# A change to a kernel

A Trainium2 kernel in Tile. Each change is traced through the code before it is run; then its result is given, and at the end why.

## The inputs

From the reference program:

~~~python
D_MODEL = 1024
BATCH = 1
SEQ = 512
DEPTH = 1
M_HEADS = 4
M_HEAD_DIM = 256
M_WIDTH = M_HEADS * M_HEAD_DIM
M_CHUNK = 64
CONV_WIDTH = 4
N_HEADS = 8
N_KV_GROUPS = 2
N_HPG = N_HEADS // N_KV_GROUPS
N_HEAD_DIM = 64
N_WIDTH = N_HEADS * N_HEAD_DIM
N_KV_WIDTH = N_KV_GROUPS * N_HEAD_DIM
CMP_BLOCK = 32
CMP_STRIDE = 16
CMP_HIDDEN = 128
SEL_BLOCK = 64
SEL_TOPK = 16
WINDOW = 512
Q_BLOCK = 128
ROPE_THETA = 500000.0
ROPE_DIM = N_HEAD_DIM // 4
NORM_EPS = 1e-6
NEG = -1e30
FORCE = 1e9
IN_SPLITS = (
    ("m_q", M_WIDTH), ("m_k", M_WIDTH), ("m_v", M_WIDTH), ("m_o", M_WIDTH), ("m_z", M_WIDTH),
    ("m_i", M_HEADS), ("m_f", M_HEADS),
    ("n_q", N_WIDTH), ("n_kc", N_KV_WIDTH), ("n_vc", N_KV_WIDTH),
    ("n_ks", N_KV_WIDTH), ("n_vs", N_KV_WIDTH), ("n_kw", N_KV_WIDTH), ("n_vw", N_KV_WIDTH),
    ("n_g", 3 * N_HEADS), ("n_z", N_WIDTH),
    ("g_a", D_MODEL), ("g_b", D_MODEL),
)
IN_WIDTH = sum(w for _, w in IN_SPLITS)
~~~

The reference program's inputs, by name, type and shape:

~~~text
x: float32 [1, 512, 1024]
positions: int32 [1, 512]
norm_g: float32 [1, 1024]
w_in: float32 [1, 1024, 8992]
conv_q_w: float32 [1, 4, 1024]
conv_q_b: float32 [1, 1024]
conv_k_w: float32 [1, 4, 1024]
conv_k_b: float32 [1, 1024]
b_igate: float32 [1, 4]
b_fgate: float32 [1, 4]
mh_norm_g: float32 [1, 1024]
cmp_pos_k: float32 [1, 32, 64]
cmp_w1_k: float32 [1, 2048, 128]
cmp_w2_k: float32 [1, 128, 64]
cmp_pos_v: float32 [1, 32, 64]
cmp_w1_v: float32 [1, 2048, 128]
cmp_w2_v: float32 [1, 128, 64]
b_nsa_gate: float32 [1, 24]
w_branch_a: float32 [1, 1024, 1024]
w_branch_b: float32 [1, 512, 1024]
w_out: float32 [1, 1024, 1024]
final_norm_g: float32 [1024]
~~~

## The kernel

This version passes the check below. Parts that the changes do not touch are left out, as marked.

~~~python
from collections import deque
import numpy as np
import concourse.bacc as _bacc
import concourse.bass as bass
import concourse.tile as tile
from concourse import mybir
from concourse._compat import with_exitstack
from concourse.bass_utils import run_bass_kernel_spmd
F32 = mybir.dt.float32
F32R = mybir.dt.float32r
I32 = mybir.dt.int32
AF = mybir.ActivationFunctionType
OP = mybir.AluOpType
AX = mybir.AxisListType.X
T = 512
D = 1024
NT = T // 128
ND = D // 128
EPS = 1e-6
BIG = 1e30
NEGINF = -3.0e38
FILL = 3
START_FILL = 12
LAG = 3
NORM_FILL = 30
MQ, MK, MV, MO, MZ, MI = 0, 1024, 2048, 3072, 4096, 5120
NQ, NKC, NVC, NKS, NVS, NKW, NVW = 5128, 5640, 5768, 5896, 6024, 6152, 6280
NG, NZ, GA, GB = 6408, 6432, 6944, 7968
NCMP = 31
CI, CTRI, CROT, CCAUS, CDM, CCM, CC01, CINV, CEND = np.cumsum(
    [0, 128, 128, 128, 512, 128, 128, 128, 8]
).tolist()
def _constants():
    c = np.zeros((128, CEND), np.float32)
    p = np.arange(128)
    c[:, CI : CI + 128] = np.eye(128)
    c[:, CTRI : CTRI + 128] = p[:, None] <= p[None, :]
    for base in (0, 64):
        for i in range(8):
# ... lines 40 to 52 left out
def build(
    ctx, tc, x, positions, norm_g, w_in, conv_q_w, conv_q_b, conv_k_w, conv_k_b, b_igate,
    b_fgate, mh_norm_g, cmp_pos_k, cmp_w1_k, cmp_w2_k, cmp_pos_v, cmp_w1_v, cmp_w2_v,
    b_nsa_gate, w_branch_a, w_branch_b, w_out, final_norm_g, consts, out,
):
    nc = tc.nc
    ordered = {"act", "dve"}
    class Engine:
        def __init__(self, eng, name):
            self.eng, self.name = eng, name
        def __getattr__(self, op):
            fn = getattr(self.eng, op)
            def call(*args, **kw):
                ins = fn(*args, **kw)
                if self.name in ordered:
                    tc.keep_in_program_order(ins)
                return ins
            return call
    keep = tc.keep_in_program_order
    pe, pool = Engine(nc.tensor, "pe"), nc.gpsimd
    act, dve = Engine(nc.scalar, "act"), Engine(nc.vector, "dve")
    A = act.activation
    pers = ctx.enter_context(tc.tile_pool(name="pers", bufs=1))
    wp = ctx.enter_context(tc.tile_pool(name="wp", bufs=2))
    dram = ctx.enter_context(tc.tile_pool(name="dram", bufs=1, space=bass.MemoryType.DRAM))
    psum = ctx.enter_context(tc.tile_pool(name="psum", bufs=2, space=bass.MemoryType.PSUM))
    def bank(tag, bufs):
        return psum.tile([128, 512], F32, name=tag, tag=tag, bufs=bufs)
    PP = lambda: bank("pp", 3)
    PS = lambda: bank("ps", 2)
    PT = lambda: bank("pt", 2)
    PO = lambda: bank("po", 1)
    def f(ap):
        return ap.bitcast(F32)
    cpos = pers.tile([128, 32], F32, name="cpos")
    li = pers.tile([128, NT, 4], F32, name="li")
    lf = pers.tile([128, NT, 4], F32, name="lf")
    Fc = pers.tile([128, NT, 4], F32, name="Fc")
    rotR = pers.tile([128, 128], F32R, name="rotR")
    cst = pers.tile([128, CEND], F32, name="cst")
    ident = cst[:, CI : CI + 128]
    mhalf = pers.tile([128, 4], F32, name="mhalf")
    pool.memset(mhalf, -0.5)
    def rsqrt(pl, v, n, tag):
        r = pl.tile([128, n], F32, name=tag + "r", tag=tag + "r")
        t = pl.tile([128, n], F32, name=tag + "t", tag=tag + "t")
        pool.tensor_tensor(r, v, mhalf[:, :n], OP.pow)
        dve.tensor_tensor(t, v, r, OP.mult)
        dve.tensor_tensor(t, t, r, OP.mult)
        dve.tensor_scalar(t, t, -0.5, 1.5, OP.mult, OP.add)
        dve.tensor_tensor(r, r, t, OP.mult)
        return r
    def split(src, hi, lo, eng="a"):
        if eng == "a":
            A(hi, src, AF.Copy)
        elif eng == "p":
            pool.tensor_scalar(hi, src, 1.0, 1.0, OP.mult, OP.mult)
        else:
            dve.tensor_copy(hi, src)
        dve.tensor_tensor(lo, src, f(hi), OP.subtract)
    wv = w_in[0].rearrange("(k p) c -> p k c", p=128)
    def weights(src, eng="a"):
        nk, n = src.shape[1], src.shape[2]
        raw = wp.tile([128, nk, n], F32, name="wr", tag="wr", bufs=3)
        nc.sync.dma_start(raw, src)
        hi = wp.tile([128, nk, n], F32R, name="wh", tag="wh", bufs=4)
        lo = wp.tile([128, nk, n], F32R, name="wl", tag="wl", bufs=4)
        split(raw, hi, lo, eng)
        return hi, lo
    def wcols(c0):
        return weights(wv[:, :, c0 : c0 + 128])
    def wwide(view, c0):
        ws = [weights(view[:, k : k + 4, c0 : c0 + 256]) for k in (0, 4)]
        return (lambda k: ws[k // 4][0][:, k % 4, :]), (lambda k: ws[k // 4][1][:, k % 4, :])
    def mm3(ps, lh, ll, rh, rl, ks, start=True, stop=True):
        n = len(ks)
        for i, k in enumerate(ks):
            a, b, c, d = lh(k), ll(k), rh(k), rl(k)
            pe.matmul(ps, a, c, start=start and i == 0, stop=False)
            pe.matmul(ps, a, d, start=False, stop=False)
            pe.matmul(ps, b, c, start=False, stop=stop and i == n - 1)
    class Stream:
        def __init__(self, ahead):
            self.ahead, self.jobs, self.ready, self.cur = ahead, deque(), deque(), None
        def add(self, load, gen):
            self.jobs.append((load, gen))
        def fetch(self):
            while self.jobs and len(self.ready) < self.ahead:
                load, gen = self.jobs.popleft()
                self.ready.append((load(), gen))
        def step(self, n):
            while n:
                if self.cur is None:
                    self.fetch()
                    if not self.ready:
                        return
                    w, gen = self.ready.popleft()
                    self.cur = gen(w)
                    self.fetch()
                n -= 1
                if next(self.cur, self) is self:
                    self.cur = None
        def run(self, jobs=1):
            for _ in range(jobs):
                self.step(1)
                while self.cur is not None:
                    self.step(1)
        def drain(self):
            while self.cur is not None or self.jobs or self.ready:
                self.step(1)
    def passes(ps, lh, ll, rh, rl, nk):
        for k in range(nk):
            a, b, c, d = lh(k), ll(k), rh(k), rl(k)
            pe.matmul(ps, a, c, start=k == 0, stop=False)
            yield
            pe.matmul(ps, a, d, start=False, stop=False)
            yield
            pe.matmul(ps, b, c, start=False, stop=k == nk - 1)
            if k < nk - 1:
                yield
    def cols(c0, post, parts=1):
        def gen(w):
            ps = PP()
            n = T // parts
            for i in range(parts):
                ts = slice(i * n, i * n + n)
                yield from passes(
                    ps[:, ts], lambda k: w[0][:, k, :], lambda k: w[1][:, k, :],
                    lambda k: hTh[:, k, ts], lambda k: hTl[:, k, ts], ND,
                )
                if i < parts - 1:
                    yield
            post(ps)
# ... lines 186 to 188 left out
    def gate_ab(base, j):
        def post(ps):
            s = np0.tile([128, T], F32, name="sg", tag="sg", bufs=2)
            A(s, ps, AF.Tanh, scale=0.5)
            nc.sync.dma_start(gD[base, j], s)
        cols(base + j * 128, post)
    prm = pers.tile([128, 8, 11], F32, name="prm")
    gates = pers.tile([128, NT, 24], F32, name="gates")
    sel = pers.tile([128, 4], F32R, name="sel")
    cs = pers.tile([128, NT, 4], F32, name="cs")
    em = pers.tile([128, NT, 4], F32, name="em")
    lfs = pers.tile([128, NT, 4], F32, name="lfs")
    hTh = pers.tile([128, ND, T], F32R, name="hTh", tag="hTh")
    hTl = pers.tile([128, ND, T], F32R, name="hTl", tag="hTl")
    ghl = pers.tile([128, T], F32R, name="ghl")
    gate = pers.tile([128, NT, D], F32, name="gate", tag="gate")
    vD = dram.tile([128, NT, D], F32, name="vD")
    gD = {
        (b, j): dram.tile([128, T], F32, name=f"gD{b}_{j}") for b in (GA, GB) for j in range(ND)
    }
    nsa0 = tc.tile_pool(name="nsa0", bufs=1)
    np0 = nsa0.__enter__()
    vsw = np0.tile([128, NT, 2, 2, 2, 64], F32R, name="vsw")
    Ct = np0.tile([128, T], F32, name="Ct")
    St = np0.tile([128, T], F32, name="St")
    gp = np0.tile([128, NT, 32], F32, name="gp")
    tiny = np0.tile([128, 640], F32, name="tiny")
    posT = tiny[:, 256:260]
    wrp = tc.tile_pool(name="wrp", bufs=1, reuse_waits="tile")
    wr_ = wrp.__enter__()
    pairs = {(0, 0): "R0", (1, 0): "R1", (0, 1): "R2", (1, 1): "R3"}
    def quarter(view, i, j):
        qs = [wr_.tile([128, 2, 512], F32, name="R", tag=pairs[i, j], bufs=2) for _ in range(2)]
        for n, q in enumerate(qs):
            ks = slice(i * 4 + n * 2, i * 4 + n * 2 + 2)
            nc.sync.dma_start(q, view[:, ks, j * 512 : j * 512 + 512])
        return qs
    def next_matrix():
        pairs[0, 0], pairs[1, 0] = pairs[1, 0], pairs[0, 0]
    def quarters(view, order=((0, 0), (1, 0), (0, 1), (1, 1))):
        return {ij: quarter(view, *ij) for ij in order}
    vview = wv[:, :, MV : MV + D]
    def hilo(qs):
        out = []
        for q in qs:
            hi = wp.tile([128, 2, 512], F32R, name="wh", tag="wh", bufs=4)
            lo = wp.tile([128, 2, 512], F32R, name="wl", tag="wl", bufs=4)
            split(q, hi, lo)
            out.append((hi, lo))
        return out
    with tc.tile_pool(name="ph0", bufs=2, side="right") as p0, tc.tile_pool(
        name="small", bufs=1, side="right"
    ) as sp:
        SW = 288
        xts = [p0.tile([128, D], F32, name="xt", tag="xt", bufs=4) for _ in range(NT)]
        raw = sp.tile([128, ND, SW], F32, name="sraw")
        grow = p0.tile([128, D], F32, name="grow", bufs=1)
        keep(nc.scalar.dma_start(grow[96:97, :], norm_g))
        act.preload_act_table_set("natural_log_exp_and_others")
        ordered.add("pe")
        zero = p0.tile([128, 384], F32R, name="zero", bufs=1)
        dve.memset(f(zero), 0.0)
        dve.memset(grow[:96, :], 0.0)
        idle = PO()
        def warm(n):
            for _ in range(n):
                pe.matmul(idle[:, :256], zero[:, :128], zero[:, 128:], start=True, stop=True)
        warm(9)
        for hs in (slice(0, 512), slice(512, D)):
            nc.sync.dma_start(xts[0][:, hs], x[0, 0:128, hs])
        nc.sync.dma_start(cst[:, :CTRI], consts[:, :CTRI])
        nc.sync.dma_start(xts[1], x[0, 128:256, :])
        for k in (0, 4):
            ks = slice(k, k + 4)
            nc.sync.dma_start(raw[:, ks, 0:128], wv[:, ks, NVS : NVS + 128])
            nc.sync.dma_start(raw[:, ks, 128:280], wv[:, ks, NVW : NVW + 152])
            nc.sync.dma_start(raw[:, ks, 280:288], wv[:, ks, MI : MI + 8])
        for tb in range(2, NT):
            nc.sync.dma_start(xts[tb], x[0, tb * 128 : (tb + 1) * 128, :])
        one = p0.tile([128, 128], F32, name="one", bufs=1)
        pool.memset(one, 1.0)
        gB = []
        for hf in range(2):
            ps = PS()
            pe.matmul(ps, one[:97], grow[:97, hf * 512 : hf * 512 + 512], start=True, stop=True)
            gB.append(ps)
        warm(6)
        shi = sp.tile([128, ND, SW], F32R, name="shi")
        slo = sp.tile([128, ND, SW], F32R, name="slo")
        def small_hi(k, eng):
            ks = slice(k, k + 2)
            if eng == "a":
                A(shi[:, ks], raw[:, ks], AF.Copy)
            else:
                keep(pool.tensor_scalar(shi[:, ks], raw[:, ks], 1.0, 1.0, OP.mult, OP.mult))
        def small_lo(k):
            ks = slice(k, k + 2)
            dve.tensor_tensor(slo[:, ks], raw[:, ks], f(shi[:, ks]), OP.subtract)
        ssq = p0.tile([128, NT + 1], F32, name="ssq", bufs=1)
        rs = []
        def squares(tb):
            sq = p0.tile([128, D], F32, name="sq", tag="sq", bufs=1)
            for n in range(1 if tb else 2):
                hs = slice(0, D) if tb else slice(n * 512, n * 512 + 512)
                part = ssq[:, NT * n + tb : NT * n + tb + 1]
                A(sq[:, hs], xts[tb][:, hs], AF.Square, accum_out=part, scale=D**-0.5)
        def factor(tb):
            v = p0.tile([128, 1], F32, name="v", tag="v", bufs=4)
            r = p0.tile([128, 1], F32, name="r", tag="r", bufs=4)
            rs.append(r)
            keep(pool.tensor_scalar(v, ssq[:, tb : tb + 1], EPS, None, OP.add))
            if tb == 0:
                keep(pool.tensor_tensor(v, v, ssq[:, NT : NT + 1], OP.add))
            keep(pool.tensor_tensor(r, v, mhalf[:, 0:1], OP.pow))
        def stats(tb):
            squares(tb)
            factor(tb)
        bif = sp.tile([128, 8], F32, name="bif")
        bng = sp.tile([128, 24], F32, name="bng")
        for j in (0, 1):
            for base in (GA, GB):
                gate_ab(base, j)
        def evacuate(tb, ps):
            pv = ps[:, 0:256].rearrange("p (b g d) -> p b g d", b=2, g=2)
            for b in range(2):
                split(pv[:, b], vsw[:, tb, b, :, 0, :], vsw[:, tb, b, :, 1, :])
            dve.tensor_tensor(gp[:, tb, 0:24], ps[:, 256:280], bng, OP.add)
            dve.tensor_tensor(gp[:, tb, 24:32], ps[:, 280:288], bif, OP.add)
        stats(0)
        blk = [slice(tb * 128, tb * 128 + 128) for tb in range(NT)]
        banks = {}
        def normed(tb, hf):
            hs = slice(hf * 512, hf * 512 + 512)
            xv = xts[tb][:, hs]
            dve.scalar_tensor_tensor(xv, xv, rs[tb][:, 0:1], gB[hf], OP.mult, OP.mult)
        def turned(tb, hf, bank):
            for k in range(4):
                o = hf * 512 + k * 128
                pe.transpose(bank[:, k * 128 : (k + 1) * 128], xts[tb][:, o : o + 128], ident)
            banks[tb, hf] = bank.rearrange("p (k t) -> p k t", k=4)
        def high(tb, hf):
            A(hTh[:, hf * 4 : hf * 4 + 4, blk[tb]], banks[tb, hf], AF.Copy)
        def whole(tb, hf):
            q = gate[:, tb // 2 * 2 + hf].rearrange("p (k t) -> p k t", k=4)
            A(q[:, :, tb % 2 * 128 : tb % 2 * 128 + 128], banks[tb, hf], AF.Copy)
        def low(tb, hf):
            ks = slice(hf * 4, hf * 4 + 4)
            dve.tensor_tensor(
                hTl[:, ks, blk[tb]], banks[tb, hf], f(hTh[:, ks, blk[tb]]), OP.subtract
            )
        sums = {}
        def some_of(tb, kind, ks, stop=False):
            ks = list(ks)
            start = tb not in sums
            if start:
                sums[tb] = PP()
            for k in ks:
                l = (hTl if kind == "lh" else hTh)[:, k, blk[tb]]
                r = (slo if kind == "hl" else shi)[:, k, :]
                pe.matmul(
                    sums[tb][:, :SW], l, r, start=start and k == ks[0], stop=stop and k == ks[-1]
                )
        lo4, hi4 = range(4), range(4, 8)
        normed(0, 0)
        turned(0, 0, PT())
        warm(3)
        normed(0, 1)
        turned(0, 1, PT())
        stats(1)
        small_hi(0, "p")
        high(0, 0)
        high(0, 1)
        small_hi(2, "a")
        warm(4)
        low(0, 0)
        normed(1, 0)
        turned(1, 0, PP())
        some_of(0, "hh", lo4)
        normed(1, 1)
        turned(1, 1, idle)
        low(0, 1)
        small_hi(6, "p")
        high(1, 0)
        high(1, 1)
        small_hi(4, "a")
        small_lo(0)
        small_lo(2)
        low(1, 0)
        low(1, 1)
        some_of(0, "lh", lo4)
        some_of(1, "hh", lo4)
        some_of(0, "hh", hi4)
        some_of(0, "lh", hi4)
        some_of(1, "hh", hi4)
        some_of(0, "hl", lo4)
        some_of(1, "hl", lo4)
        some_of(1, "lh", lo4)
        some_of(1, "lh", hi4)
        whole(0, 0)
        whole(0, 1)
        stats(2)
        small_lo(6)
        small_lo(4)
        some_of(0, "hl", (6, 7, 4, 5), stop=True)
        some_of(1, "hl", (6, 7, 4, 5), stop=True)
        whole(1, 0)
        whole(1, 1)
        stats(3)
        nc.sync.dma_start(bif[:, 0:4], b_igate[0].partition_broadcast(128))
        nc.sync.dma_start(bif[:, 4:8], b_fgate[0].partition_broadcast(128))
        nc.sync.dma_start(bng, b_nsa_gate[0].partition_broadcast(128))
        for hf in range(2):
            normed(2, hf)
            turned(2, hf, PT())
        three = idle, PS()
        for hf in range(2):
            normed(3, hf)
            turned(3, hf, three[hf])
        vq = quarters(vview, ((0, 0), (1, 0)))
        for tb in (2, 3):
            for hf in range(2):
                high(tb, hf)
                low(tb, hf)
            if tb == 2:
                evacuate(0, sums[0])
        w1 = hilo(vq[0, 0])
        evacuate(1, sums[1])
        for tb in (3, 2):
            for hf in (1, 0):
                whole(tb, hf)
        for tb in (2, 3):
            some_of(tb, "hh", lo4)
            some_of(tb, "hl", lo4)
            some_of(tb, "hh", hi4)
            some_of(tb, "hl", hi4)
            some_of(tb, "lh", lo4)
            some_of(tb, "lh", hi4, stop=True)
        ordered.discard("pe")
        evacuate(2, sums[2])
        stream.fetch()
        vq.update(quarters(vview, ((0, 1), (1, 1))))
        evacuate(NT - 1, sums[3])
        sp.tile([128, 120], F32, name="pad")
    wino = tc.tile_pool(name="wino", bufs=1, reuse_waits="tile")
    wn = wino.__enter__()
    parts = {
        k: (wn.tile([128, 4, 256], F32R, name=k + "h"), wn.tile([128, 4, 256], F32R, name=k + "l"))
        for k in ("S2", "S3", "S1", "S4")
    }
    for i, k in enumerate(("A11", "A12", "A21", "A22")):
        r, c = slice(i // 2 * 256, i // 2 * 256 + 256), slice(i % 2 * 4, i % 2 * 4 + 4)
        parts[k] = hTh[:, c, r], hTl[:, c, r]
    def token_sums():
        a11, a12, a21, a22 = (gate[:, q].rearrange("p (k t) -> p k t", k=4) for q in range(4))
        t = dve.tensor_tensor
# ... lines 444 to 448 left out
        yield
        split(c, *parts["S2"])
        split(a, *parts["S3"])
        yield
        split(b, *parts["S1"])
        split(d, *parts["S4"])
    def plus(dst, a, b, held=lambda ins: ins):
        for d, x, y in zip(dst, a, b):
            held(dve.tensor_tensor(d, x, y, OP.add))
        return dst
    def product(banks, k, ws, start=True, tbs=(0, 1), cs=slice(0, 512)):
        ah, al = parts[k]
        for tb in tbs:
            ts = slice(tb * 128, tb * 128 + 128)
            for c in range(4):
                wh, wl = (w[:, c % 2, cs] for w in ws[c // 2])
                first, last = start and c == 0, c == 3
                m = lambda l, r, first=False, last=False: pe.matmul(
                    banks[tb][:, cs], l, r, start=first, stop=last, skip_group_check=True
                )
                m(ah[:, c, ts], wh, first)
                m(ah[:, c, ts], wl)
                m(al[:, c, ts], wh, False, last)
    WS = lambda: [wn.tile([128, 2, 512], F32, name="T", tag="T", bufs=4) for _ in range(2)]
    def winograd(qs, target, sink, between=(), w1=None):
        between = dict(between)
        def keep(banks, tag):
            out = []
            for tb, b in enumerate(banks):
                t = wn.tile([128, 512], F32, name=tag, tag=f"{tag}{tb}")
                A(t, b, AF.Copy)
                out.append(t)
            return out
        def finish(j, half, banks, kept, op):
            for i in range(2):
                tb = half * 2 + i
                t = target(j, tb)
                dve.tensor_tensor(t, banks[i], kept[i], op)
                sink(j, tb, t)
        def do(name):
            for fn in between.get(name, ()):
                fn()
        b11, b21, b12, b22 = qs[0, 0], qs[1, 0], qs[0, 1], qs[1, 1]
        X = [PS() for _ in range(2)]
        product(X, "A11", w1 or hilo(b11))
        do("P1")
        a = keep(X, "ka")
        Z = [PP() for _ in range(2)]
        w2 = hilo(b21)
# ... lines 498 to 508 left out
        do("P6")
        z = keep(X, "kz")
        w7 = hilo(t3)
        t4 = plus(t2, t2, b21)
        product(X, "S3", w7, False)
        do("P7")
        w = keep(X, "kw")
        w4 = hilo(t4)
        t1 = plus(WS(), b11, b12)
# ... lines 518 to 521 left out
        Y = [PT() for _ in range(2)]
# ... lines 523 to 527 left out
    def staged(j, tb):
        return wn.tile([128, 512], F32, name="cq", tag="cq", bufs=2)
    def part(j, tb):
        return gate[:, tb, j * 512 : j * 512 + 512]
    def v_out(j, tb, t):
        if t.space == bass.MemoryType.PSUM:
            c = staged(j, tb)
            A(c, t, AF.Copy)
            t = c
        nc.sync.dma_start(vD[:, tb, j * 512 : j * 512 + 512], t)
    def o_out(j, tb, t):
        A(part(j, tb), t, AF.Tanh, scale=0.5)
    zt = []
    def z_out(j, tb, t):
        if not zt:
            zt.append(wn.tile([128, D], F32, name="zt", tag="zt"))
        u = zt[0][:, tb % 2 * 512 : tb % 2 * 512 + 512]
        A(u, t, AF.Tanh, scale=0.5)
        dve.scalar_tensor_tensor(u, u, 1.0, t, OP.add, OP.mult)
        g = part(j, tb)
        dve.scalar_tensor_tensor(g, g, 1.0, u, OP.add, OP.mult)
    def params():
        nc.sync.dma_start(cst[:, CTRI:], consts[:, CTRI:])
        rows = wn.tile([128, D], F32, name="zt", tag="zt")[:11]
        crow = tiny[:32, 384:512]
        pi = tiny[:4, 512:640].bitcast(I32)
        nc.sync.dma_start(pi, positions[0].rearrange("(a b) -> a b", a=4))
        nc.sync.dma_start(crow[0:16, :], cmp_pos_k[0].rearrange("(a b) d -> a (b d)", b=2))
        nc.sync.dma_start(crow[16:32, :], cmp_pos_v[0].rearrange("(a b) d -> a (b d)", b=2))
        r0 = 0
        for a in (conv_q_w, conv_q_b, conv_k_w, conv_k_b, mh_norm_g):
            src = a[0] if len(a.shape) == 3 else a
            nc.sync.dma_start(rows[r0 : r0 + src.shape[0], :], src)
            r0 += src.shape[0]
        yield
        pool.tensor_scalar(rotR, cst[:, CROT : CROT + 128], 1.0, 1.0, OP.mult, OP.mult)
        ps = PP()
        for k in range(8):
# ... lines 566 to 574 left out
    def angles():
        ang = tiny[:, 0:64].rearrange("p (i b j) -> p i b j", i=2, b=NT)
        kk = tiny[:, 64:128].rearrange("p (i b j) -> p i b j", i=2, b=NT)
        sc = tiny[:, 128:192].rearrange("p (i b j) -> p i b j", i=2, b=NT)
        inv = cst[:, CINV : CINV + 8]
        for i in range(2):
            dve.tensor_tensor(
# ... lines 582 to 585 left out
        MAGIC = 12582912.0
# ... lines 587 to 596 left out
        pads = wn.tile([128, D], F32, name="zt", tag="zt")
# ... lines 598 to 602 left out
        for g in range(2):
            for o in (0, 8):
                dve.tensor_copy(cpad[:, :, g, o : o + 8], sc[:, 1])
                dve.tensor_copy(spad[:, :, g, o : o + 8], sc[:, 0])
        A(gates, gp[:, :, 0:24], AF.Tanh, scale=0.5)
        dve.tensor_scalar(gates, gates, 0.5, 0.5, OP.mult, OP.add)
        dve.tensor_copy(li, gp[:, :, 24:28])
        fa = tiny[:, 260:276].rearrange("p (b h) -> p b h", b=NT)
        fe = tiny[:, 276:292].rearrange("p (b h) -> p b h", b=NT)
        fz = tiny[:, 292:308].rearrange("p (b h) -> p b h", b=NT)
        fq = tiny[:, 308:324].rearrange("p (b h) -> p b h", b=NT)
        A(fa, gp[:, :, 28:32], AF.Abs)
        A(fe, fa, AF.Exp, scale=-1.0)
        dve.tensor_scalar(fz, fe, 2.0, None, OP.add)
# ... lines 617 to 623 left out
        dve.tensor_tensor(fz, fa, fz, OP.mult)
        dve.scalar_tensor_tensor(lf, gp[:, :, 28:32], 0.0, fz, OP.min, OP.subtract)
        yield
        for src, dst in ((cpad, Ct), (spad, St)):
# ... lines 628 to 632 left out
            A(dst, ps, AF.Copy)
    sums = token_sums()
    step = lambda: next(sums, None)
    job = stream.run
    more = params()
    load = lambda: next(more)
    turn = angles()
    winograd(vq, staged, v_out, {
        "P1": (step,), "t3": (job,), "t2": (job, load), "P2": (step,), "w6": (job, step, job),
        "P6": (ordered.clear,), "P7": (lambda: next(more, None),), "P4": (lambda: next(turn),), "P5": (lambda: next(turn, None),),
    }, w1)
    next_matrix()
    winograd(quarters(wv[:, :, MO : MO + D]), part, o_out)
    for base in (GA, GB):
        gate_ab(base, 2)
    next_matrix()
    winograd(quarters(wv[:, :, MZ : MZ + D]), staged, z_out, {"P6": (job,), "P4": (job,)})
    wino.__exit__(None, None, None)
    wrp.__exit__(None, None, None)
# ... lines 652 to 655 left out
    nsa = tc.tile_pool(name="nsa", bufs=1)
    np_ = nsa.__enter__()
    KC = [np_.tile([128, 2, 2, 32], F32R, name=f"KC{g}") for g in range(2)]
    VC = [np_.tile([128, 2, 2, 64], F32R, name=f"VC{g}") for g in range(2)]
    rp = tc.tile_pool(name="rope", bufs=2)
    rpp = rp.__enter__()
    yb_pool = tc.tile_pool(name="ybp", bufs=1, side="right")
    ybp = yb_pool.__enter__()
    ybh = ybp.tile([128, 4, T], F32R, name="ybh")
    ybl = ybp.tile([128, 4 * T + 264], F32R, name="ybl")[:, : 4 * T]
# ... lines 666 to 668 left out
    def silu2(dst, ps, pl, tag, bufs=2):
        t = pl.tile([128, T], F32, name="sl", tag=tag, bufs=bufs)
        A(t, ps, AF.Tanh, scale=0.5)
        dve.scalar_tensor_tensor(dst, t, 1.0, ps, OP.add, OP.mult)
    def rope_a(ps):
        h = rpp.tile([128, T], F32R, name="rh", tag="rh")
        l = rpp.tile([128, T], F32R, name="rl", tag="rl")
        split(ps, h, l)
        a = rpp.tile([128, T], F32, name="ra", tag="ra")
        dve.tensor_tensor(a, ps, Ct, OP.mult)
        return h, l, a
    def rope_b(h, l, a):
        pr = PP()
        pe.matmul(pr, rotR, h, start=True, stop=False)
        pe.matmul(pr, rotR, l, start=False, stop=True)
        b = rpp.tile([128, T], F32, name="rb", tag="rb", bufs=1)
        dve.tensor_tensor(b, pr, St, OP.mult)
        dve.tensor_tensor(a, a, b, OP.add)
        return a
    cmp_pool = tc.tile_pool(name="cmp", bufs=1, side="right")
    cp = cmp_pool.__enter__()
    Xs, W1, W2, roped = [], [], [], {}
    for i, (w1, w2) in enumerate(((cmp_w1_k, cmp_w2_k), (cmp_w1_v, cmp_w2_v))):
        W1.append(cp.tile([128, 16, 128], F32, name=f"w1t{i}"))
        W2.append(cp.tile([128, 2, 64], F32, name=f"w2t{i}"))
    def blocks(i):
        def post(ps):
            w1, w2 = ((cmp_w1_k, cmp_w2_k), (cmp_w1_v, cmp_w2_v))[i]
            nc.sync.dma_start(W1[i], w1[0].rearrange("(j q) h -> q j h", q=128))
            for g in range(2):
                nc.sync.dma_start(W2[i][:, g, :], w2[0])
            Z = cp.tile([128, 2, 256], F32, name=f"Z{i}")
            for g in range(2):
# ... lines 702 to 708 left out
            X = cp.tile([128, 16, 2, 32], F32, name=f"X{i}")
# ... lines 710 to 719 left out
    def hidden(i):
        ph = PS()
        for j in range(16):
            pe.matmul(
# ... lines 724 to 726 left out
        u = cp.tile([128, 64], F32, name=f"u{i}")
        u2 = cp.tile([128, 64], F32, name=f"u2{i}")
# ... lines 729 to 736 left out
    def compress_k(hd):
        pk = PS()
        pe.matmul(pk[:, 0:64], W2[0].rearrange("p g d -> p (g d)"), hd, start=True, stop=True)
        for g in range(2):
            for hh in range(2):
                s = slice(hh * 64, hh * 64 + 64)
                split(pk[s, g * 32 : g * 32 + 32], KC[g][s, 0, hh, :], KC[g][s, 1, hh, :])
    def compress_v(hd):
        pk = PS()
        pe.matmul(pk[:64, 0:64], hd, W2[1][:, 0, :], start=True, stop=True)
        for g in range(2):
            for hh in range(2):
                s = slice(hh * 32, hh * 32 + 32)
                split(pk[g * 32 : g * 32 + 32, 0:64], VC[g][s, hh, 0, :], VC[g][s, hh, 1, :])
            dve.tensor_copy(VC[g][64:128], f(VC[g][0:64]))
    KK = [[np_.tile([128, 2, T], F32R, name=f"k{g}{i}") for i in range(2)] for g in range(2)]
    def keys(b, k):
        for g in range(2):
            s = slice(g * 64, g * 64 + 64)
            o = slice((1 - g) * 64, (1 - g) * 64 + 64)
            kh, kl = KK[g][0][:, b], KK[g][1][:, b]
            A(kh[s, :], k[s, :], AF.Copy)
            dve.tensor_tensor(kl[s, :], k[s, :], f(kh[s, :]), OP.subtract)
            nc.sync.dma_start(f(kh[o, :]), f(kh[s, :]))
            nc.sync.dma_start(f(kl[o, :]), f(kl[s, :]))
    heads = {}
    def queries(c):
        def post(ps):
            roped["q", c] = rope_a(ps)
        cols(NQ + c * 128, post)
    def query_heads(c):
        H, L, a = roped.pop(("q", c))
        q = rope_b(H, L, a)
        Th = []
        for hh in range(2):
            s = slice(hh * 64, hh * 64 + 64)
            o = slice((1 - hh) * 64, (1 - hh) * 64 + 64)
            t = rpp.tile([128, T], F32R, name="Th", tag=f"Th{hh}")
            A(t[s, :], q[s, :], AF.Copy)
            dve.tensor_tensor(t[o, :], q[s, :], f(t[s, :]), OP.subtract)
            Th.append(t)
        heads[c] = H, L, Th
    def kpost(b):
        def post(ps):
            roped["k", b] = rope_a(ps)
        return post
    outs = {}
    def zpath(c):
        def post(ps):
            oc = outs.pop(c)
            nz = rpp.tile([128, T], F32, name="nz", tag="z", bufs=1)
            silu2(nz, ps, rpp, "slt", 1)
            dve.scalar_tensor_tensor(oc, oc, 0.5, nz, OP.mult, OP.mult)
            split(oc, ybh[:, c, :], ybl[:, c, :])
        cols(NZ + c * 128, post)
    queries(0)
    later = [(base, j) for j in range(3, ND) for base in (GA, GB)]
    def some(n):
        for base, j in later[:n]:
            gate_ab(base, j)
        del later[:n]
# ... lines 798 to 804 left out
    def mgate():
        pool.memset(f(ghl), 0.0)
        pool.memset(f(sel), 0.0)
        for o in (0, 32):
            keep(dve.tensor_copy(sel[o : o + 4, :], ident[0:4, 0:4]))
        ones = np_.tile([128, 128], F32, name="ones")
        pool.memset(ones, 1.0)
        dve.memset(lfs[:, 0], 0.0)
        for tb in range(1, NT):
# ... lines 814 to 816 left out
        fl = lambda t: t.rearrange("p b h -> p (b h)")
        pe.matmul(pg[:, 0:16], cst[:, CTRI : CTRI + 128], fl(lf), start=True, stop=False)
        pe.matmul(pg[:, 0:16], ones, fl(lfs), start=False, stop=True)
        dve.tensor_copy(Fc, pg[:, 0:16].rearrange("p (b h) -> p b h", b=NT))
        dve.tensor_tensor(cs, li, Fc, OP.subtract)
        yield
        pc = PP()
        for tb in range(NT):
            pe.transpose(pc[:4, tb * 128 : tb * 128 + 128], cs[:, tb], ident)
        gx = rpp.tile([4, T], F32, name="gx", tag="rb", bufs=1)
        cT = rpp.tile([4, T], F32, name="cT", tag="z", bufs=1)
        dve.tensor_copy(cT, pc[:4, :])
        dve.tensor_tensor_scan(gx, cT, cT, 0.0, OP.max, OP.max)
        split(gx, ghl[0:4, :], ghl[32:36, :], "d")
        for _ in range(4):
            yield
        pm = PP()
        for tb in range(NT):
# ... lines 835 to 852 left out
    ap_ = tc.tile_pool(name="att", bufs=2)
    at = ap_.__enter__()
    causal = cst[:, CCAUS : CCAUS + 512]
    POFF = [0, 128, 384, 768]
    KOFF = [0, 512, 896, 1152]
    gv = gates.rearrange("p b (h r) -> p b h r", r=3)
    cm = cst[:, CCM : CCM + 128].rearrange("p (b n) -> p b n", b=NT)
    c01 = cst[:, CC01 : CC01 + 128].rearrange("p (b n) -> p b n", b=NT)
    comp = {}
    def compressed(c):
        g = c // 2
        H, L, _ = heads[c]
        psc = PP()
        kcv = KC[g].rearrange("p i g n -> p (i g n)")
        for qb in range(NT):
            qs, o = slice(qb * 128, qb * 128 + 128), qb * 128
            pe.matmul(psc[:, o : o + 128], H[:, qs], kcv, start=True, stop=False)
            pe.matmul(psc[:, o : o + 64], L[:, qs], kcv[:, 0:64], start=False, stop=True)
        sc = at.tile([128, NT, 2, 32], F32, name="sc", tag="sc", bufs=1)
        mx = at.tile([128, 8, 8], F32, name="mx", tag="mx")[:, 0, :]
# ... lines 873 to 896 left out
        pc = at.tile([128, T], F32R, name="pc", tag="pc", bufs=1)
# ... lines 898 to 900 left out
    def softmax_block(c, hh, b, qb, pss, P, st):
        n = (qb + 1) * 128
        pv = P[:, POFF[qb] : POFF[qb] + n]
        dve.tensor_tensor_reduce(
            out=pv, in0=pss, in1=causal[:, 512 - n : 512], scale=-0.125,
            scalar=-NEGINF, op0=OP.add, op1=OP.min, accum_out=st[:, 0, qb : qb + 1],
        )
        A(pv, pv, AF.Exp, bias=st[:, 0, qb : qb + 1], scale=-1.0, accum_out=st[:, 1, qb : qb + 1])
    def score(c, hh, b, qb, pair):
        kh, kl = KK[c // 2]
        n = (qb + 1) * 128
        tq = heads[c][2][hh][:, qb * 128 : qb * 128 + 128]
        if qb == 0:
            if b == 0:
                pss = PS()
                pe.matmul(pss[:, :256], tq, kh[:, :, :128], start=True, stop=False)
                pe.matmul(pss[:, :256], tq, kl[:, :, :128], start=False, stop=True)
                for i in range(2):
                    softmax_block(c, hh, i, 0, pss[:, i * 128 : i * 128 + 128], *pair[i])
            return
        pss = PS()
        pe.matmul(pss[:, :n], tq, kh[:, b, :n], start=True, stop=False)
        pe.matmul(pss[:, :n], tq, kl[:, b, :n], start=False, stop=True)
        P, st = pair[b]
        softmax_block(c, hh, b, qb, pss[:, :n], P, st)
# ... lines 926 to 931 left out
    def ptrans(P, kb):
        n = 512 - kb * 128
        pt = PT()
        for qb in range(kb, NT):
            pe.transpose(
                pt[:, (qb - kb) * 128 : (qb - kb) * 128 + 128],
                P[:, POFF[qb] + kb * 128 : POFF[qb] + kb * 128 + 128], ident,
            )
        th = at.tile([128, 512], F32R, name="pth", tag="pth", bufs=3)
        tl = at.tile([128, 512], F32R, name="ptl", tag="ptl", bufs=3)
        split(pt[:, :n], th[:, :n], tl[:, :n])
        return th, tl
    def pvmul(c, b, kb, po, th, tl):
        n = 512 - kb * 128
        vl = vsw[:, kb, b, c // 2].rearrange("p h d -> p (h d)")
        pe.matmul(po[:, kb * 128 :], vl, th[:, :n], start=False, stop=False)
        pe.matmul(po[:, kb * 128 :], vl, tl[:, :n], start=False, stop=b == 1 and kb == 3)
    def collect(c, hh, po):
        s = slice(hh * 64, hh * 64 + 64)
        if hh == 0:
            outs[c] = at.tile([128, T], F32, name="oc", tag="oc")
        oc = outs[c]
        A(oc[s, :], po[64:128, :], AF.Copy)
        dve.tensor_tensor(oc[s, :], po[0:64, :], oc[s, :], OP.add)
        if hh == 1:
            zpath(c)
            stream.jobs.rotate(1)
    units = [(c, hh, b) for c in range(4) for hh in range(2) for b in range(2)]
    side = []
    def tick(n=FILL):
        stream.step(n)
        for gen in list(side):
            if next(gen, side) is side:
                side.remove(gen)
    def new_p():
        return (
            at.tile([128, 1280], F32, name="P", tag="P", bufs=3),
            at.tile([128, 8, NT], F32, name="st", tag="st", bufs=4),
        )
# ... lines 971 to 977 left out
    for i, (c, hh, b) in enumerate(units):
# ... lines 979 to 994 left out
        for kb in range(NT):
            tt = ptrans(cur[0], kb)
            tick()
            def apply(c=c, hh=hh, b=b, kb=kb, tt=tt):
                if b == 0 and kb == 0:
                    acc[0] = PO()
                    vc = VC[c // 2][:, hh].rearrange("p i d -> p (i d)")
                    pe.matmul(acc[0], vc, comp[c], start=True, stop=False)
                pvmul(c, b, kb, acc[0], *tt)
                if b == 1 and kb == 3:
                    collect(c, hh, acc[0])
# ... lines 1006 to 1018 left out
    yap = ctx.enter_context(tc.tile_pool(name="yap", bufs=1))
    yah = yap.tile([128, ND, T], F32R, name="yah", tag="yah")
    yal = yap.tile([128, ND, T], F32R, name="yal", tag="yal")
    sgp = ctx.enter_context(tc.tile_pool(name="sgp", bufs=3))
    mlp = tc.tile_pool(name="ml", bufs=1)
    mp = mlp.__enter__()
    later_only = cst[:, CDM : CDM + 128].unsqueeze(1).broadcast_to([128, NT, 128])
    qk, vv, ready = {}, {}, set()
    def conv(i, h, e):
        def post(ps):
            if e == 0:
                qk[i, h] = (
                    mp.tile([128, 2, T], F32R, name=f"qkh{i}", tag=f"qkh{i}"),
                    mp.tile([128, 2, T], F32R, name=f"qkl{i}", tag=f"qkl{i}"),
# ... lines 1033 to 1036 left out
            u = mp.tile([128, T], F32, name="u", tag="u", bufs=2)
            A(u, ps, AF.Identity, bias=w(4), scale=w(3))
            for s in (1, 2, 3):
                dve.scalar_tensor_tensor(u[:, s:], ps[:, : T - s], w(3 - s), u[:, s:], OP.mult, OP.add)
            th = mp.tile([128, T], F32, name="th", tag="th", bufs=1)
            A(th, u, AF.Tanh, scale=0.5)
            dve.scalar_tensor_tensor(u, th, 1.0, u, OP.add, OP.mult)
            split(u, hi[:, e], lo[:, e])
            ready.add((i, h, e))
        cols((MQ, MK)[i] + (h * 2 + e) * 128, post)
    def values(h):
        v = wp.tile([128, NT, 256], F32, name="wr", tag="wr", bufs=3)
        nc.sync.dma_start(v, vD[:, :, h * 256 : h * 256 + 256])
        vh = mp.tile([128, NT * 258 + 120], F32R, name="vh", tag="vh")[:, : NT * 258]
        vh = vh.rearrange("p (b d) -> p b d", b=NT)
        vl = mp.tile([128, NT, 256], F32R, name="vl", tag="vl")
        vv[h] = vh, vl
        pool.memset(f(vh[:, :, 256:257]), 1.0)
        pool.memset(f(vh[:, :, 257:258]), 0.0)
        split(v, vh[:, :, 0:256], vl)
    wav = w_branch_a[0].rearrange("(k p) c -> p k c", p=128)
    wbv = w_branch_b[0].rearrange("(k p) c -> p k c", p=128)
    wov = w_out[0].rearrange("(k p) c -> p k c", p=128)
    merged = []
    def branch(base, j, yh, yl, nk):
        def gen(w):
# ... lines 1063 to 1069 left out
            if base == GB:
                if not merged:
                    merged.append(pers.tile([128, ND, T], F32, name="mB", tag="hTh"))
                dve.scalar_tensor_tensor(merged[0][:, j], s, 1.0, ps, OP.add, OP.mult)
            else:
                keep(dve.scalar_tensor_tensor(s, s, 1.0, ps, OP.add, OP.mult))
                merge(j, s)
        def load():
            halves[base, j] = sgp.tile([128, T], F32, name="s", tag="s")
            nc.sync.dma_start(halves[base, j], gD[base, j])
            if nk == ND:
                return weights(wav[:, :, j * 128 : j * 128 + 128])
            if j % 2 == 0:
                halves["w"] = weights(wbv[:, :, j * 128 : j * 128 + 256])
            return halves["w"]
# ... lines 1085 to 1093 left out
    for h in range(4):
        (qh, ql), (kh, kl) = qk[0, h], qk[1, h]
        vh, vl = vv[h]
        pgb = PS()
        sl = sel[:, h : h + 1].broadcast_to([128, 128])
        pe.matmul(pgb, sl, ghl, start=True, stop=True)
        dg = mp.tile([128, T], F32, name="dg", tag="dg")
        dve.tensor_tensor(
# ... lines 1102 to 1104 left out
        Dm = mp.tile([128, 1280], F32, name="Dm", tag="Dm")
        for sb in range(NT):
            o, n = KOFF[sb], 512 - sb * 128
            bias = cs[:, sb, h : h + 1]
            A(Dm[:, o : o + 128], dg[:, sb * 128 : sb * 128 + 128], AF.Exp, bias=bias, scale=-1.0)
            if n > 128:
                A(Dm[:, o + 128 : o + n], pgb[:, (sb + 1) * 128 :], AF.Exp, bias=bias, scale=-1.0)
        Sh = mp.tile([128, 1280], F32R, name="Sh", tag="Sh")
        Sl = mp.tile([128, 1280], F32R, name="Sl", tag="Sl")
        for sb in range(NT):
            o, n = KOFF[sb], 512 - sb * 128
            pss = PS()
            ss = slice(sb * 128, sb * 128 + 128)
            mm3(
# ... lines 1119 to 1122 left out
            dve.scalar_tensor_tensor(dv, pss[:, :n], 0.015625, dv, OP.mult, OP.mult)
            split(dv, Sh[:, o : o + n], Sl[:, o : o + n])
            stream.step(6)
        num = mp.tile([128, NT, 258], F32, name="num", tag="num")
        bs = mp.tile([128, NT, 6], F32, name="bs", tag="bs")
        mv = mp.tile([128, NT, 2], F32, name="mv", tag="mv")
        for tb in range(NT):
            po = PO() if tb == 2 else PT()
            for sb in range(tb + 1):
                a = KOFF[sb] + (tb - sb) * 128
# ... lines 1133 to 1144 left out
        rho = mp.tile([128, NT], F32, name="rho", tag="rho")
        va = mp.tile([128, NT], F32, name="va", tag="va")
# ... lines 1147 to 1154 left out
        for tb in range(NT):
# ... lines 1156 to 1166 left out
        for e in range(2):
            pt = PT()
            for tb in range(NT):
                pe.transpose(
# ... lines 1171 to 1180 left out
    with tc.tile_pool(name="fin", bufs=1, reuse_waits="tile") as fp:
        meh = fp.tile([128, ND, T], F32R, name="meh")
        mel = fp.tile([128, ND, T], F32R, name="mel")
        Sh_ = pers.tile([128, 4, 4, 256], F32R, name="mSh", tag="hTl")
        Sl_ = pers.tile([128, 4, 4, 256], F32R, name="mSl", tag="gate")
# ... lines 1186 to 1190 left out
        def merged_sums(i):
            a, b = merged[0][:, i], merged[0][:, i + 4]
            a1, a2, b1, b2 = a[:, :256], a[:, 256:], b[:, :256], b[:, 256:]
            dve.tensor_tensor(b2, a2, b2, OP.subtract)
            dve.tensor_tensor(a2, a1, a2, OP.subtract)
            dve.tensor_tensor(a1, b2, a1, OP.subtract)
            dve.tensor_tensor(b1, a1, b1, OP.add)
            sums_split(i, a, 0)
        def sums_split(i, t, c):
            split(
                t, Sh_[:, i, c : c + 2, :].rearrange("p s t -> p (s t)"),
                Sl_[:, i, c : c + 2, :].rearrange("p s t -> p (s t)"),
            )
        waiting = deque()
        def settle():
            j = waiting.popleft()
            m = merged[0][:, j]
            split(m, meh[:, j], mel[:, j])
            return j
        def merge(j, s):
            m = merged[0][:, j]
            keep(dve.tensor_tensor(m, s, m, OP.add))
            waiting.append(j)
            if len(waiting) > 1:
                k = settle()
                if k in (4, 5, 6):
                    merged_sums(k - 4)
# ... lines 1218 to 1220 left out
        def tiles(tag, bufs):
            return [fp.tile([128, 2, 512], F32, name=tag, tag=tag, bufs=bufs) for _ in range(2)]
        def load(i, j, ts):
            for n, t in enumerate(ts):
                ks = slice(i * 4 + n * 2, i * 4 + n * 2 + 2)
                nc.sync.dma_start(t, wov[:, ks, j * 512 : j * 512 + 512])
            return ts
        def added(ts, more):
            for t, m in zip(ts, more):
                pool.dma_start(t, m, accum_op=OP.add)
            return ts
# ... lines 1232 to 1236 left out
        stream.run()
        t3 = plus(tiles("T", 4), b12, b22, keep)
        stream.run()
        b21 = load(1, 0, tiles("R", 8))
        stream.run()
        t2 = plus(tiles("T", 4), t3, b11, keep)
        stream.run()
        w1 = hilo(b11)
# ... lines 1245 to 1251 left out
        xo = yap.tile([128, NT, D], F32, name="xo", tag="yah")
        for tb in range(NT):
            nc.sync.dma_start(xo[:, tb], x[0, tb * 128 : tb * 128 + 128, :])
        late = yap.tile([128, 8, 512], F32, name="late", tag="yal")
        fg = late[:, 6:8].rearrange("p a c -> p (a c)")
        nc.sync.dma_start(fg, final_norm_g.partition_broadcast(128))
        junk = pers.tile([128, ND, T], F32, name="junk", tag="hTh")
        fs = fp.tile([128, NT, 4], F32, name="fs")
        fb = fp.tile([128, NT], F32, name="fb")
        fr = fp.tile([128, NT], F32, name="fr")
        def aside(banks, n, j, half, scale):
            for i, bank in enumerate(banks):
                t, tb = late[:, n * 2 + i], half * 2 + i
                A(t, bank, AF.Copy, scale=scale)
                pool.dma_start(xo[:, tb, j * 512 : j * 512 + 512], t, accum_op=OP.add)
        def join(tb, cs, bank, scale=0.5):
            xv = xo[:, tb, cs]
            dve.scalar_tensor_tensor(xv, bank, scale, xv, OP.mult, OP.add)
        def square(tb, cs, n):
            j = junk[:, tb * 2 + n % 2, : cs.stop - cs.start]
            A(j, xo[:, tb, cs], AF.Square, accum_out=fs[:, tb, n : n + 1], scale=D**-0.5)
        def times(tb, cs):
            dve.tensor_tensor(xo[:, tb, cs], xo[:, tb, cs], fg[:, cs], OP.mult)
        def begin(tb):
            keep(pool.tensor_scalar(fb[:, tb : tb + 1], fs[:, tb, 0:1], EPS, None, OP.add))
        def more(tb, n):
            v = fb[:, tb : tb + 1]
            keep(pool.tensor_tensor(v, v, fs[:, tb, n : n + 1], OP.add))
        def factor(tb, n):
            more(tb, n)
            keep(pool.tensor_tensor(fr[:, tb : tb + 1], fb[:, tb : tb + 1], mhalf[:, 0:1], OP.pow))
        def store(tb, cs, queue=nc.sync):
            queue.dma_start(out[0, tb * 128 : tb * 128 + 128, cs], xo[:, tb, cs])
        def scaled(tb, cs, queue=nc.sync):
            A(xo[:, tb, cs], xo[:, tb, cs], AF.Copy, scale=fr[:, tb : tb + 1])
            store(tb, cs, queue)
        def both(tb, cs):
            xv = xo[:, tb, cs]
            dve.scalar_tensor_tensor(xv, xv, fr[:, tb : tb + 1], fg[:, cs], OP.mult, OP.mult)
        L, R = slice(0, 512), slice(512, 1024)
        def left(tb, bank):
            join(tb, L, bank)
            square(tb, L, 0)
            times(tb, L)
            begin(tb)
        X = [PS() for _ in range(2)]
        product(X, "M11", w1)
        aside(X, 0, 0, 0, 0.5)
        Z = [PP() for _ in range(2)]
# ... lines 1301 to 1306 left out
        V = [PT() for _ in range(2)]
# ... lines 1308 to 1321 left out
        Y = [PP() for _ in range(3)]
# ... lines 1323 to 1331 left out
        w3 = [
            tuple(wp.tile([128, 2, 512], F32R, name=t, tag=t, bufs=4) for t in ("wh", "wl"))
# ... lines 1334 to 1381 left out
_INS = (
# ... lines 1383 to 1386 left out
def kernel(**inputs):
# ... lines 1388 to 1390 left out
    aps = {
        k: nc.dram_tensor(k, a.shape, mybir.dt.from_np(a.dtype), kind="ExternalInput").ap()
        for k, a in arrays.items()
    }
    out = nc.dram_tensor("out", (1, T, D), F32, kind="ExternalOutput").ap()
# ... lines 1396 to 1400 left out
~~~

## The check

Each version is built for the chip and then run in the instruction-level simulator with its race detector on. The run must end, and the outputs must be finite and agree with the reference within bounds. A version can fail by a data race, a semaphore race, a deadlock, NaN or inf, wrong values, a read of memory that it has not written, or a refusal by the build. The simulator fills memory that was never written with NaN and refuses most reads of bytes that still belong to an earlier tile. Tile gives a tile its slot at its first write; tiles of one tag take their slots in the order in which the code first writes them, while other ready work may be reordered; a deadlock over slots is found when the kernel is built. The race detector takes semaphore waits and drains, with what follows from them, as order. Queue order serves between TensorE's matmuls and transposes, except in the row-tile case below; on another engine it does not order a compute instruction's write after an earlier compute instruction's read, whatever the distance. It also counts as data races, when nothing orders them, two engines on one PSUM bank and 32-partition quadrant, reads included; two matmuls from different row tiles of one tiling mode into one bank and quadrant; and two Pool instructions in which different Q7 cores both read or both write the same 16 partitions, the cores being counted from each operand's start partition. A wait on an engine's compute instruction covers its earlier compute instructions. Most reads of SBUF or PSUM bytes last written under another tensor's name are refused, padding included.

## Change 1, to the kernel above

~~~diff
--- before.py
+++ after.py
@@ -245,6 +245,7 @@
         grow = p0.tile([128, D], F32, name="grow", bufs=1)
         keep(nc.scalar.dma_start(grow[96:97, :], norm_g))
         act.preload_act_table_set("natural_log_exp_and_others")
+        keep(nc.scalar.dma_start(cst[:, :CTRI], consts[:, :CTRI]))
         ordered.add("pe")
         zero = p0.tile([128, 384], F32R, name="zero", bufs=1)
         dve.memset(f(zero), 0.0)
@@ -256,7 +257,6 @@
         warm(9)
         for hs in (slice(0, 512), slice(512, D)):
             nc.sync.dma_start(xts[0][:, hs], x[0, 0:128, hs])
-        nc.sync.dma_start(cst[:, :CTRI], consts[:, :CTRI])
         nc.sync.dma_start(xts[1], x[0, 128:256, :])
         for k in (0, 4):
             ks = slice(k, k + 4)
@@ -303,17 +303,14 @@
         def stats(tb):
             squares(tb)
             factor(tb)
-        bif = sp.tile([128, 8], F32, name="bif")
-        bng = sp.tile([128, 24], F32, name="bng")
+        bias = sp.tile([128, 32], F32, name="bias")
         for j in (0, 1):
             for base in (GA, GB):
                 gate_ab(base, j)
         def evacuate(tb, ps):
             pv = ps[:, 0:256].rearrange("p (b g d) -> p b g d", b=2, g=2)
-            for b in range(2):
-                split(pv[:, b], vsw[:, tb, b, :, 0, :], vsw[:, tb, b, :, 1, :])
-            dve.tensor_tensor(gp[:, tb, 0:24], ps[:, 256:280], bng, OP.add)
-            dve.tensor_tensor(gp[:, tb, 24:32], ps[:, 280:288], bif, OP.add)
+            split(pv, vsw[:, tb, :, :, 0, :], vsw[:, tb, :, :, 1, :])
+            dve.tensor_tensor(gp[:, tb], ps[:, 256:288], bias, OP.add)
         stats(0)
         blk = [slice(tb * 128, tb * 128 + 128) for tb in range(NT)]
         banks = {}
@@ -349,61 +346,65 @@
                     sums[tb][:, :SW], l, r, start=start and k == ks[0], stop=stop and k == ks[-1]
                 )
         lo4, hi4 = range(4), range(4, 8)
+        stats(1)
         normed(0, 0)
         turned(0, 0, PT())
         warm(3)
         normed(0, 1)
         turned(0, 1, PT())
-        stats(1)
         small_hi(0, "p")
+        small_hi(2, "a")
         high(0, 0)
-        high(0, 1)
-        small_hi(2, "a")
-        warm(4)
-        low(0, 0)
         normed(1, 0)
         turned(1, 0, PP())
+        high(0, 1)
+        normed(1, 1)
         some_of(0, "hh", lo4)
-        normed(1, 1)
         turned(1, 1, idle)
-        low(0, 1)
+        small_hi(4, "a")
         small_hi(6, "p")
         high(1, 0)
         high(1, 1)
-        small_hi(4, "a")
+        low(0, 0)
         small_lo(0)
+        low(0, 1)
         small_lo(2)
         low(1, 0)
         low(1, 1)
+        some_of(0, "hh", hi4)
         some_of(0, "lh", lo4)
         some_of(1, "hh", lo4)
-        some_of(0, "hh", hi4)
+        some_of(1, "hh", hi4)
         some_of(0, "lh", hi4)
-        some_of(1, "hh", hi4)
         some_of(0, "hl", lo4)
         some_of(1, "hl", lo4)
         some_of(1, "lh", lo4)
         some_of(1, "lh", hi4)
+        stats(2)
         whole(0, 0)
         whole(0, 1)
-        stats(2)
-        small_lo(6)
-        small_lo(4)
-        some_of(0, "hl", (6, 7, 4, 5), stop=True)
-        some_of(1, "hl", (6, 7, 4, 5), stop=True)
+        stats(3)
         whole(1, 0)
         whole(1, 1)
-        stats(3)
-        nc.sync.dma_start(bif[:, 0:4], b_igate[0].partition_broadcast(128))
-        nc.sync.dma_start(bif[:, 4:8], b_fgate[0].partition_broadcast(128))
-        nc.sync.dma_start(bng, b_nsa_gate[0].partition_broadcast(128))
-        for hf in range(2):
-            normed(2, hf)
-            turned(2, hf, PT())
+        for o, b in ((0, b_nsa_gate), (24, b_igate), (28, b_fgate)):
+            nc.sync.dma_start(bias[:, o : o + b.shape[1]], b[0].partition_broadcast(128))
+        normed(2, 0)
+        turned(2, 0, PT())
+        small_lo(4)
+        some_of(0, "hl", (4, 5))
+        some_of(1, "hl", (4, 5))
+        small_lo(6)
+        some_of(0, "hl", (6, 7), stop=True)
+        some_of(1, "hl", (6, 7), stop=True)
+        normed(2, 1)
+        turned(2, 1, PT())
+        some_of(2, "hh", lo4)
         three = idle, PS()
-        for hf in range(2):
-            normed(3, hf)
-            turned(3, hf, three[hf])
+        normed(3, 0)
+        turned(3, 0, three[0])
+        some_of(2, "hh", hi4)
+        normed(3, 1)
+        turned(3, 1, three[1])
         vq = quarters(vview, ((0, 0), (1, 0)))
         for tb in (2, 3):
             for hf in range(2):
@@ -417,9 +418,10 @@
             for hf in (1, 0):
                 whole(tb, hf)
         for tb in (2, 3):
-            some_of(tb, "hh", lo4)
+            if tb == 3:
+                some_of(tb, "hh", lo4)
+                some_of(tb, "hh", hi4)
             some_of(tb, "hl", lo4)
-            some_of(tb, "hh", hi4)
             some_of(tb, "hl", hi4)
             some_of(tb, "lh", lo4)
             some_of(tb, "lh", hi4, stop=True)
~~~

### Trace

1. The diff, hunk by hunk.
 - Hunk 1: adds `keep(nc.scalar.dma_start(cst[:, :CTRI], consts[:, :CTRI]))` on the ScalarE queue, 128 columns of `cst`.
 - Hunk 2: removes the same load from the sync queue.
 - Hunk 3: `bif` [128,8] and `bng` [128,24] become one `bias` [128,32] in `sp`; `evacuate` does one `split` over both b and one add into `gp[:, tb]`.
 - Hunk 4: reorders `stats`, `small_hi`, `high`, `low`, `normed`, `turned`, `some_of`, `whole` for blocks 0 and 1; drops `warm(4)`; loads `bias` in three DMAs; moves `some_of(2, "hh", lo4)` and `some_of(2, "hh", hi4)` up among the transposes of blocks 2 and 3 (tag `pp`, `hTh`, `shi`).
 - Hunk 5: the late loop issues the "hh" group only for tb == 3.

2. The `cst` load. `cst` is a `pers` tile, and its columns 0:128 are first read as `ident` in `turned(0, 0, PT())`, traced after the new DMA. The same bytes arrive under the same name, and Tile supplies the completion wait. The Trainium skill's DMA page makes plain loads legal from the ACT queue (HWDGE). The rest, `cst[:, CTRI:]`, is still loaded in `params`. Nothing else writes columns 0:128 in the printed lines. Closed.

3. `bias` and `evacuate`. The loop gives `(0, b_nsa_gate)`, `(24, b_igate)`, `(28, b_fgate)`. The old targets were 24, 4 and 4 wide, so `b.shape[1]` must be 24, 4, 4 for the old `[0].partition_broadcast(128)` to have fitted. The ranges 0:24, 24:28, 28:32 cover all 32 columns. `ps[:, 256:288]` against `bias` therefore pairs 256:280 with the NSA gate and 280:288 with i then f, the same sums as before. Size: 32 + 96 bytes became 128 bytes per partition.

4. The wider `split`. `pv` is [128, 2, 2, 64], contiguous in 256 columns. `vsw[:, tb, :, :, 0, :]` from [128, NT, 2, 2, 2, 64] is [128, 2, 2, 64] with steps 256, 128, 1. Both sides have four dims, partition included. One tensor input of the subtract is in PSUM (`pv`) and the other is `vsw` in SBUF, which the VectorE limit of one PSUM tensor input allows. The new add has `ps` in PSUM and `bias` in SBUF. Legal.

5. Block 0 reads after the reorder. `some_of(0, "hh", lo4)` reads `hTh[:, 0..3, 0:128]` and `shi[:, 0..3]`. Before it come `small_hi(0, "p")`, `small_hi(2, "a")` and `high(0, 0)`. `some_of(0, "hh", hi4)` needs `shi` 4..7 and `high(0, 1)`; `small_hi(4, "a")`, `small_hi(6, "p")` and `high(0, 1)` all stand above it. The "lh" groups need `low(0, 0)` and `low(0, 1)`, both above.

6. Block 1 and the "hl" groups. `some_of(1, "hh", ...)` follows `high(1, 0)` and `high(1, 1)`; "lh" follows `low(1, *)`. "hl" lo4 follows `small_lo(0)` and `small_lo(2)`, which write `slo` 0..3. "hl" (4, 5) follows `small_lo(4)`, and "hl" (6, 7) follows `small_lo(6)` with `stop=True` on k = 7. Each of k = 0..7 occurs once per kind. Sound.

7. PSUM slots: can the early `sums[2]` deadlock? Tag `pp` has 3 buffers. Requests in order of first write: the bank of `turned(1, 0, PP())`, `sums[0]`, `sums[1]`, then `sums[2]`. The fourth reuses the first slot, whose last readers are `low(1, 0)` and `whole(1, 0)`. Both are traced above `some_of(2, "hh", lo4)` and depend on nothing from block 2. The `pt` banks of `turned(0, 0)` and `turned(0, 1)` end at `whole(0, 0)` and `whole(0, 1)`, above `turned(2, *)`. `idle` holds block 1's second half until `whole(1, 1)`, above `turned(3, 0, three[0])`. `three`'s `PS()` is the third `ps` tile after the two `gB` banks; with 2 buffers, is it held up by `gB`? `normed(3, 0)` is the last reader of `gB[0]` and precedes `turned(3, 1, three[1])`, the first write of that bank. No cycle.

8. `stats(1)` moved ahead of `normed(0, 0)`. It uses ACT for the square and Pool for `factor`; the square reads `xts[1]`, and `normed(1, 0)` overwrites `xts[1]` later, with Tile's write-after-read wait. `sq` has one buffer, used only by ACT. `stats(2)` and `stats(3)` also precede their `normed`, and `rs` is appended in the order 0, 1, 2, 3, so `rs[tb]` is right. Closed.

9. The moved block 2 groups: who writes `hTh[:, k, blk[2]]` before they read? The new sequence is `normed(2, 0)`, `turned(2, 0, PT())`, the "hl" groups of 0 and 1, `normed(2, 1)`, `turned(2, 1, PT())`, then `some_of(2, "hh", lo4)`. With kind "hh", `l = (hTl if kind == "lh" else hTh)[:, k, blk[tb]]`, so the stationary operand is `hTh[:, 0..3, 256:384]`. `turned` writes only the PSUM bank and records `banks[tb, hf]`; it does not write `hTh`.

10. The writer is `high(tb, hf)`: `A(hTh[:, hf * 4 : hf * 4 + 4, blk[tb]], banks[tb, hf], AF.Copy)`. Calls before that point are `high(0, 0)`, `high(0, 1)`, `high(1, 0)`, `high(1, 1)`, which write columns 0:256 only. `high(2, 0)` and `high(2, 1)` are still in the loop `for tb in (2, 3): for hf in range(2): high(tb, hf)`, after `vq = quarters(...)`, below both moved groups. Does any other line write those columns first? `whole` writes `gate`, and `low` writes `hTl`. `stream` is not stepped before this. No other writer is printed.

11. Could scheduling put `high(2, *)` first? Tile takes dependencies from the traced order, so `high(2, 0)` after the matmul is a write after a read and must wait for it; the matmul has no producer to wait for. Moreover `ordered` still holds "pe" here, so PE keeps its program order. The read comes first on every schedule. `hTh` is a single-buffer `pers` tile, and columns 256:384 have never been written under that name. `some_of(2, "hh", hi4)` repeats this with k = 4..7.

12. Hunk 5: for tb == 2 the late loop skips "hh", so no later matmul re-adds the right product. The bad terms also stay in `sums[2]`, since "hl" and "lh" accumulate onto it; `evacuate(2, sums[2])` would carry them on.

13. Forecast: the builder has slots and legal operands, and blocks 0 and 1 are consistent. The first fault met is certain on every schedule: `some_of(2, "hh", lo4)` loads `hTh[:, 0, 256:384]` before `high(2, 0)` writes it. NaN in `sums[2]` would only be its consequence. A read of memory never written is forecast.

Verdict before the run: it reads memory that it has not written, or goes out of bounds (chance of passing: 2 in 100).

### Result

The version read memory that it had not written, or went out of bounds.

~~~text
RuntimeError: Attempt to read data for sbuf tensor hTh_80 (id: 19) accessed memory that's uninitialized
~~~

## Trying a fix

Steps 9 to 11 found this fault. `hTh_80` is the tile `hTh`; the uninitialized bytes are columns 256:384, which `some_of(2, "hh", lo4)` reads before `high(2, 0)`, and the hi4 group repeats the slip. `high(2, 0)` and `high(2, 1)` must move above their groups, which keeps the early matmuls.

~~~diff
--- before.py
+++ after.py
@@ -399,8 +399,10 @@
         normed(2, 1)
         turned(2, 1, PT())
+        high(2, 0)
         some_of(2, "hh", lo4)
         three = idle, PS()
         normed(3, 0)
         turned(3, 0, three[0])
+        high(2, 1)
         some_of(2, "hh", hi4)
         normed(3, 1)
@@ -409,5 +411,6 @@
         for tb in (2, 3):
             for hf in range(2):
-                high(tb, hf)
+                if tb == 3:
+                    high(tb, hf)
                 low(tb, hf)
             if tb == 2:
~~~

Each half of block 2 in `hTh` now has its writer traced above its matmuls, so Tile makes the matmuls wait. The copies need only `turned(2, 0)` and `turned(2, 1)`, both earlier, so ScalarE and TensorE order form no cycle. No tile is added, and `low(2, *)` still follows its copy. What remains is a second fault in the reordered blocks or the wider `split`, which the first stop may have hidden; the trace finds none. Chance of passing: 88 in 100.

The patched version passed the check.

The run confirms that the read of unwritten `hTh` is gone and that the check finds no second fault behind it; the patched version was not run on a chip. The patch cures the fault and keeps both early "hh" groups. Each group now waits for its own copy. `high(2, 0)` could also stand directly after `turned(2, 0, PT())`.

## Why change 1 failed

The rule comes from the check: for most reads, this matmul's included, no read before a write of those bytes. Tile takes dependencies from the traced order, so it adds no wait for a write that is traced after its reader. Before the change, the "hh" groups of blocks 2 and 3 stood below the loop that called `high` for both blocks, and that placement protected them.

A chip would be harmed (not run): by the code, stale bytes enter `sums[2]` and the right "hh" product is never added, as the late loop skips it for tb == 2.

The trace in hindsight. Steps 9 to 11 decided it, and they hold: reader, writer and traced order. The message confirms the tensor, though not the columns; the patched version, which only moves the two copies of block 2, bears out the rest. Step 12's dropped right product is part of the same fault, and the patched version computes it from written data. The patched version keeps the `cst` move, the single `bias` and the wide `split`, and it passed, which settles steps 2 to 4 for the simulator. Step 7's slot order passed too, with `sums[2]` as the fourth `pp` tile. Its words that `low(1, 0)` and `whole(1, 0)` depend on nothing from block 2 hold for data only: ScalarE keeps its program order, so `whole(1, 0)` comes after the squares of `stats(2)` and `stats(3)`. These do not wait for `sums[2]`, so there is still no cycle. Step 10 speaks of printed writers only.

To carry over. When an instruction is moved earlier, check that every write of the bytes it reads is still traced above it. Here the operand of the matmuls is written by the copy from PSUM, and the transpose alone does not write it.
